# A change to a kernel

A Trainium2 kernel in Tile for eight cores. Each change is traced through the code before it is run; then its result is given, and at the end why.

## The inputs

From the reference program:

~~~python
D_MODEL = 1024
BATCH = 1
SEQ = 1024
DEPTH = 1
EPS = 1e-6
SSM_WIDTH = 512
SSM_GROUP = 16
SSM_GROUPS = SSM_WIDTH // SSM_GROUP
SSM_STATE = 64
DT_MIN = 1e-3
DT_MAX = 1e-1
NSA_HEADS = 8
NSA_KV_HEADS = 2
GQA_RATIO = NSA_HEADS // NSA_KV_HEADS
HEAD_DIM = 64
NSA_WIDTH = NSA_HEADS * HEAD_DIM
KV_WIDTH = NSA_KV_HEADS * HEAD_DIM
CMP_LEN = 32
CMP_STRIDE = 16
CMP_HIDDEN = 256
SLC_LEN = 64
N_SEL = 16
N_LOCAL = 2
WINDOW = 512
Q_BLOCK = 128
BIG = 1e4
REL_BUCKETS = 32
REL_MAX_DIST = 128
D_FF = -(-8 * D_MODEL // (3 * 256)) * 256
IN_SIZES = [SSM_WIDTH, NSA_WIDTH] + [KV_WIDTH] * 6 + [3 * NSA_HEADS, 2 * D_MODEL]
IN_COLS = sum(IN_SIZES)
IN_SPLITS = [int(v) for v in np.cumsum(IN_SIZES)[:-1]]
kernel_name = "hybrid_s5_nsa_gated_block"
~~~

The reference program's inputs, by name, type and shape, before any split over the cores:

~~~text
x: bfloat16 [1, 1024, 1024]
norm_mix_g: bfloat16 [1, 1024]
w_in: bfloat16 [1, 1024, 3864]
ssm_a_re: bfloat16 [1, 32, 64]
ssm_a_im: bfloat16 [1, 32, 64]
ssm_log_dt: bfloat16 [1, 32]
ssm_b_re: bfloat16 [1, 32, 64, 16]
ssm_b_im: bfloat16 [1, 32, 64, 16]
ssm_c_re: bfloat16 [1, 32, 16, 64]
ssm_c_im: bfloat16 [1, 32, 16, 64]
ssm_d: bfloat16 [1, 512]
ssm_w_glu: bfloat16 [1, 512, 512]
w_up_ssm: bfloat16 [1, 512, 1024]
cmp_pos_k: bfloat16 [1, 32, 64]
cmp_pos_v: bfloat16 [1, 32, 64]
cmp_w1_k: bfloat16 [1, 2048, 256]
cmp_w2_k: bfloat16 [1, 256, 64]
cmp_w1_v: bfloat16 [1, 2048, 256]
cmp_w2_v: bfloat16 [1, 256, 64]
rel_bias: bfloat16 [32, 8]
w_up_nsa: bfloat16 [1, 512, 1024]
w_out: bfloat16 [1, 1024, 1024]
norm_ffn_g: bfloat16 [1, 1024]
w_ffn_gate: bfloat16 [1, 1024, 2816]
w_ffn_up: bfloat16 [1, 1024, 2816]
w_ffn_down: bfloat16 [1, 2816, 1024]
norm_final_g: bfloat16 [1024]
~~~

## The kernel

This version passes the check below. Parts that the changes do not touch are left out, as marked.

~~~python
import math
import numpy as np
import ml_dtypes
import concourse.bass as bass
from concourse import mybir
BF = mybir.dt.bfloat16
F32 = mybir.dt.float32
AF = mybir.ActivationFunctionType
OP = mybir.AluOpType
AX = mybir.AxisListType
NEG = -1e30
TWO_PI = 2.0 * math.pi
# ... lines 13 to 48 left out
def kernel(tc, ins, outs):
    nc = tc.nc
    V, S, P, T, D = nc.vector, nc.scalar, nc.gpsimd, nc.tensor, nc.sync
# ... lines 52 to 77 left out
    d_f = nc.inline_tensor(f_cst, name="c_f32")
    with (
        tc.sbuf_pool(name="all", bufs=1) as kp,
        tc.tile_pool(name="dram", bufs=1, space=bass.MemoryType.DRAM) as dp,
        tc.psum_pool(name="psb", bufs=2) as pb,
        tc.psum_pool(name="pss", bufs=4) as pss,
    ):
        def big(nm):
            return pb.tile([128, 1024], F32, name=nm, tag="big")
        def sm(nm, dt=F32):
            return pss.tile([128, 512 if dt == F32 else 1024], dt, name=nm, tag="sm")
        plan = {"phase": 0.0, "tiles": []}
        def room(shape, dt, end, bufs=1):
            n = int(np.prod(shape[1:])) * (4 if dt == F32 else 2) * bufs
            n = (n + 31) // 32 * 32
            busy = sorted((o, o + s_) for o, s_, e_ in plan["tiles"] if e_ >= plan["phase"])
# ... lines 94 to 101 left out
        def sb(shape, dt, nm, end=9, bufs=1):
            off, n = room(shape, dt, end, bufs)
            assert off is not None, (nm, n, plan["phase"])
            plan["tiles"].append((off, n, end))
            return kp.tile(shape, dt, name=nm, offset=off, tag="at_" + nm, bufs=bufs)
# ... lines 107 to 109 left out
        kk = sb([128, 8, 3, 128], BF, "kk")
        vv = sb([128, 8, 131], BF, "vv")
        qq = sb([128, 8, 128], BF, "qq")
        uq = sb([64, 8, 128], BF, "uq")
        hg = sb([128, 8, 64], BF, "hg")
# ... lines 115 to 117 left out
        with tc.collective(replica_groups=GROUPS, shared_outs=[t_[:] for t_ in (kk, vv, qq, uq, hg, z, oall, fin)], sems=8) as cc:
            sems = list(cc.sems)
            def exchange(dst, src, **pattern):
                sem = sems.pop(0)
                inc = cc.remote_dma_broadcast_einops(dst, src, remote_sem=sem, **pattern)
                cc.wait_inc(sem, inc, acquire=[dst])
            def a2a(dst, src, pattern):
                exchange(dst, src, rearrange=pattern)
            chain = []
            def bulk(out, in_, depth=2):
                d_ = D.dma_start(out=out, in_=in_)
                if len(chain) >= depth:
                    tc.add_manual_dep(d_.ins, chain[-depth].ins.name, mybir.DependencyInfo(mybir.DependencyClass.Sync, mybir.DependencyReason.DATA), reason="bulk chain")
                chain.append(d_)
            D.dma_start(out=x[:], in_=ins["x"][0])
            cstt = sb([128, 824], BF, "cstt")
            D.dma_start(out=cstt[:], in_=d_cst[:, :])
            ident = cstt[:, 0:128]
            jmat = cstt[:, 128:256]
            h4 = cstt[:, 256:384]
            mask = cstt[:, 384:512]
            adm = cstt[:, 512:640]
# ... lines 140 to 187 stand in the diff
            S.activation(warm[:], mhalf[:], AF.Exp)
            def rstd_of(src, nm, junk):
                ss = sb([128, 1], F32, "ss_" + nm)
                S.activation(junk, src, AF.Square, accum_out=ss[:])
                ms = sb([128, 1], F32, "ms_" + nm)
                V.tensor_scalar(ms[:], ss[:], 1.0 / 1024, EPS, OP.mult, OP.add)
                r = sb([128, 1], F32, "r_" + nm)
                P.tensor_tensor(r[:], ms[:], mhalf[:], OP.pow)
                return r
            xn = sb([128, 1024], BF, "xn")
            r1 = rstd_of(x[:], "mix", xn[:])
            xv = x[:].rearrange("t (p k) -> t k p", k=8)
            gmb = gmix[:].unsqueeze(2).to_broadcast([128, 8, 128])
            psx = sm("ps_xT", BF)
            psv = psx[:].rearrange("p (k t) -> p k t", k=8)
# ... lines 203 to 209 stand in the diff
                V.tensor_tensor(prod[:, sl], psv[:, sl], gmb[:, sl], OP.mult)
                S.copy(hhi[:, sl], prod[:, sl])
                V.tensor_tensor(hlo[:, sl], prod[:, sl], hhi[:, sl], OP.subtract)
            r8 = sb([128, 1], F32, "r8")
            V.tensor_scalar(r8[:], r1[:], 0.125, None, OP.mult)
            wselt = sb([64, 4, 240], BF, "wselt", 2)
            D.dma_start(out=wselt[:], in_=d_w[0:64, :].rearrange("p (g c) -> p g c", g=4))
            w1bd = sb([128, 32, 128], BF, "w1bd", 3)
            P.memset(w1bd[0:64, :, 64:128], 0.0)
# ... lines 219 to 228 stand in the diff
            D.dma_start(out=gsel[:], in_=d_gs[bass.ds(pid * 128, 128), :])
            wbr = []
            for t in range(4):
                t_ = sb([128, 8, 512], BF, "wbr%d" % t, 4)
                for h in range(2):
                    bulk(t_[:, 4 * h:4 * h + 4], wr[:, 4 * h:4 * h + 4, 1816 + 512 * t:1816 + 512 * t + 512])
                wbr.append(t_)
            wglu = sb([128, 4, 512], BF, "wglu", 5)
            bulk(wglu[:], ins["ssm_w_glu"][0].rearrange("(k p) n -> p k n", p=128))
            wus = sb([128, 4, 1024], BF, "wus", 5)
            wun = sb([128, 4, 1024], BF, "wun", 5)
            wout = sb([128, 8, 1024], BF, "wout", 5)
            for t_, nm, n in ((wus, "w_up_ssm", 4), (wun, "w_up_nsa", 4), (wout, "w_out", 8)):
                v_ = ins[nm][0].rearrange("(k p) n -> p k n", p=128)
# ... lines 243 to 245 left out
            wgr = ins["w_ffn_gate"][0].rearrange("(p k) n -> p k n", k=8)
            wur = ins["w_ffn_up"][0].rearrange("(p k) n -> p k n", k=8)
            wdr = ins["w_ffn_down"][0].rearrange("(m p) n -> p m n", p=128)
            def ffn_loads():
                for c in range(11):
                    if c not in wgu:
                        if room([128, 2, 8, 256], BF, 9)[0] is None:
                            return
                        wgu[c] = sb([128, 2, 8, 256], BF, "wgu%d" % c, 6.1)
                        bulk(wgu[c][:, 0], wgr[:, :, 256 * c:256 * c + 256])
                        bulk(wgu[c][:, 1], wur[:, :, 256 * c:256 * c + 256])
                for c in range(11):
                    if c not in wdt:
                        if room([128, 2, 1024], BF, 9)[0] is None:
# ... lines 260 to 265 stand in the diff
                for k in range(8):
                    if hl == 0:
                        T.matmul(pkv1[:, 0:512], h_[:, k], wkv[:, k, 0:512], start=(k == 0), stop=False, skip_group_check=True)
                        T.matmul(pkv2[:, 0:280], h_[:, k], wkv[:, k, 512:792], start=(k == 0), stop=False, skip_group_check=True)
                    else:
                        T.matmul(pkv1[:, 256:384], h_[:, k], wkv[:, k, 256:384], start=False, stop=(k == 7), skip_group_check=True)
                        T.matmul(pkv2[:, 0:128], h_[:, k], wkv[:, k, 512:640], start=False, stop=(k == 7), skip_group_check=True)
            kx = [sb([128, 2, 128], BF, "kx%d" % t, 0) for t in range(3)]
            for t, pp, o_ in ((0, pkv1, 256), (1, pkv2, 0)):
                src = pp[:, o_:o_ + 128].rearrange("p (g c) -> p g c", g=2)
                V.tensor_scalar(kx[t][:, :, 0:64], src, r1[:], None, OP.mult)
                V.scalar_tensor_tensor(kx[t][:, :, 64:128], src, r1[:], kx[t][:, :, 0:64], OP.mult, OP.subtract)
            S.activation(kx[2][:].rearrange("p g (t c) -> p t g c", t=2), pkv1[:, 0:256].rearrange("p (t g c) -> p t g c", t=2, g=2), AF.Copy, scale=r1[:])
            ksend = sb([128, 8, 3, 128], BF, "ksend", 0)
            for g in range(2):
# ... lines 281 to 284 left out
                e_ = V.tensor_copy if g == 0 else S.copy
# ... lines 286 to 288 left out
            for t, pp, o_ in ((0, pkv1, 384), (1, pkv2, 128)):
                src = pp[:, o_:o_ + 128].rearrange("p (g c) -> p g c", g=2).unsqueeze(2).to_broadcast([128, 2, 4, 64])
                dst = vsend[:, :, 64 * t:64 * t + 64].rearrange("p (g r) c -> p g r c", g=2)
# ... lines 292 to 311 left out
            S.copy(qsend[:, 4:8], psqv[:, 4:8])
            a2a(qq[:], qsend[:], "R p S f -> S p R f")
            pu = sm("ps_u")
            for k in range(8):
                T.matmul(pu[:], hhi[:, k], wu_[:, k], start=(k == 0), stop=(k == 7))
            ux = sb([128, 512], BF, "ux", 0)
            V.tensor_scalar(ux[:], pu[:], r1[:], None, OP.mult)
            psut = sm("ps_ut", BF)
            for h in range(8):
                T.transpose(psut[0:64, 128 * h:128 * h + 128], ux[:, 64 * h:64 * h + 64], ident)
            usend = sb([64, 8, 128], BF, "usend", 0)
            psutv = psut[0:64, :].rearrange("p (s t) -> p s t", s=8)
# ... lines 324 to 350 stand in the diff
                    return sb(shape, dt, nm, 2)
                psa = sm("ps_a", BF)
                T.transpose(psa[:, 0:4], A4[:, 0:128], ident[0:4, 0:4])
                T.transpose(psa[:, 4:8], A4[:, 128:256], ident[0:4, 0:4])
                T.transpose(psa[:, 64:128], CC[:, 0:128], ident[0:64, 0:64])
                T.transpose(psa[:, 128:192], CC[:, 128:256], ident[0:64, 0:64])
                T.transpose(psa[:, 192:224], post[:], ident[0:32, 0:32])
# ... lines 358 to 360 left out
                Cb = sf([128, 4, 16], "Cb")
                V.tensor_copy(Ca[:].rearrange("p g c -> p (g c)"), psa[:, 64:128])
                V.tensor_scalar(Ca[64:128].rearrange("p g c -> p (g c)"), psa[64:128, 64:128], -1.0, None, OP.mult)
                V.tensor_scalar(Cb[:].rearrange("p g c -> p (g c)"), psa[:, 128:192], -1.0, None, OP.mult)
# ... lines 365 to 371 stand in the diff
                    if add:
                        V.tensor_scalar(k_[:], src, add, MAGIC, OP.add, OP.add)
                        V.tensor_scalar(k_[:], k_[:], MAGIC, None, OP.subtract)
                        V.scalar_tensor_tensor(dst, src, add, k_[:], OP.add, OP.subtract)
                    else:
                        V.tensor_scalar(k_[:], src, MAGIC, None, OP.add)
                        V.tensor_scalar(k_[:], k_[:], MAGIC, None, OP.subtract)
                        V.tensor_tensor(dst, src, k_[:], OP.subtract)
                rnd.n = 0
                dt_ = sf([128, 4], "dt_")
                S.activation(dt_[:], ldt[:], AF.Exp)
# ... lines 383 to 386 left out
                V.tensor_scalar(ft[:], ft[:], 1.0 / TWO_PI, None, OP.mult)
                NA_ = 4 * 16
                tn = sf([128, 4, 16], "tn")
                V.tensor_tensor(tn[:], ft[:].unsqueeze(2).to_broadcast([128, 4, 16]), ncst.unsqueeze(1).to_broadcast([128, 4, 16]), OP.mult)
# ... lines 391 to 414 stand in the diff
                mg = sf([128, 4, 16], "mg")
                V.tensor_tensor(mg[:], xx[:].unsqueeze(2).to_broadcast([128, 4, 16]), ncst.unsqueeze(1).to_broadcast([128, 4, 16]), OP.mult)
                S.activation(mg[:], mg[:], AF.Exp)
                th = sf([128, 4], "th")
                S.activation(th[:], xx[:], AF.Tanh, scale=0.5)
                R_ = sf([128, 4, 16], "R_")
                I_ = sf([128, 4, 16], "I_")
                V.tensor_tensor(R_[:], mg[:], sn[:, 1].rearrange("p (g n) -> p g n", g=4), OP.mult)
                V.tensor_tensor(I_[:], mg[:], sn[:, 0].rearrange("p (g n) -> p g n", g=4), OP.mult)
                ex = mg[:, :, 8]
                em1 = sf([128, 4], "em1")
                V.scalar_tensor_tensor(em1[:], ex, 1.0, th[:], OP.add, OP.mult)
# ... lines 427 to 463 left out
                def cplx(eng, nm, i0, n, a_, b_2, op):
                    o = sf([128, 4, n, 16], nm, BF)
                    plan["phase"] += 0.01
                    u1 = sb([128, 4, n, 16], F32, nm + "_t1", plan["phase"])
                    u2 = sb([128, 4, n, 16], F32, nm + "_t2", plan["phase"])
                    sh = [128, 4, n, 16]
                    eng.tensor_tensor(u1[:], R_[:, :, i0:i0 + n].unsqueeze(3).to_broadcast(sh), a_[:].unsqueeze(2).to_broadcast(sh), OP.mult)
                    eng.tensor_tensor(u2[:], I_[:, :, i0:i0 + n].unsqueeze(3).to_broadcast(sh), b_2[:].unsqueeze(2).to_broadcast(sh), OP.mult)
                    eng.tensor_tensor(o[:], u1[:], u2[:], op)
                    return o
                PB = cplx(V, "PB", 7, 8, bs, bx, OP.add)
                PBx = cplx(V, "PBx", 7, 8, bx, bs, OP.subtract)
                CA = cplx(V, "CA", 0, 16, Ca, Cb, OP.add)
                CB = cplx(V, "CB", 8, 8, Cb, Ca, OP.subtract)
                psp = sm("ps_pt", BF)
                PT = sf([128, 8, 128], "PT", BF)
                for g in range(4):
# ... lines 481 to 499 stand in the diff
                uqf = uq[:].rearrange("p r t -> p (r t)")
                uqs = uqf.rearrange("p (j s) -> p s j", s=8)
                psU = sm("ps_U")
                for g in range(4):
# ... lines 504 to 507 left out
                S.copy(U[:].rearrange("p g j -> p (g j)"), psU[:])
                psX = big("ps_X")
# ... lines 510 to 528 left out
                for g in range(4):
                    o = psY[:, 128 * g:128 * g + 128]
                    T.matmul(o, U[:, g], MT[:, g], start=True, stop=False)
                    T.matmul(o, Gc[:, g, 0:128], CA[:, g, 8:16].rearrange("p n c -> p (n c)"), start=False, stop=False)
                    T.matmul(o, Gs[:, g, 0:128], CB[:, g].rearrange("p n c -> p (n c)"), start=False, stop=True)
                y32 = sf([128, 512], "y32")
                S.copy(y32[:], psY[:])
                y2 = sf([128, 512], "y2")
                V.tensor_tensor(y2[:], y32[:], y32[:], OP.mult)
                V.tensor_scalar(y2[:], y2[:], 0.044715, 1.0, OP.mult, OP.add)
                V.tensor_tensor(y2[:], y2[:], y32[:], OP.mult)
                S.activation(y2[:], y2[:], AF.Tanh, scale=math.sqrt(2.0 / math.pi))
                V.tensor_scalar(y32[:], y32[:], 0.5, None, OP.mult)
                zsend = sb([128, 8, 64], BF, "zsend", 4)
                for g in range(4):
                    V.scalar_tensor_tensor(zsend[:, :, 16 * g:16 * g + 16], y2[:, 128 * g:128 * g + 128].rearrange("p (t c) -> p t c", t=8), 1.0,
# ... lines 545 to 563 stand in the diff
            V.tensor_tensor(hy[:], hy[:], hx[:], OP.mult)
            S.activation(hy[:], hy[:], AF.Tanh, scale=math.sqrt(2.0 / math.pi))
            V.tensor_scalar(hx[:], hx[:], 0.5, None, OP.mult)
# ... lines 567 to 701 stand in the diff
                p_ = sm("pt_" + nm, BF)
                o = sb([128, 4, 128], BF, nm, 9)
                for k in range(4):
                    T.transpose(p_[:, 128 * k:128 * k + 128], src[:, 128 * k:128 * k + 128], ident)
# ... lines 706 to 708 left out
            pgl = sm("pgl")
            for m in range(4):
                for k in range(4):
                    T.matmul(pgl[:, 128 * m:128 * m + 128], wglu[:, k, 128 * m:128 * m + 128], zT[:, k], start=(k == 0), stop=(k == 3))
            gl = sb([128, 512], BF, "gl", 9)
            S.activation(gl[:], pgl[:], AF.Tanh, scale=0.5)
# ... lines 715 to 739 stand in the diff
                for k in range(8):
                    T.matmul(pw[:, 512 * n:512 * n + 512], tT[:, k], wout[:, k, 512 * n:512 * n + 512], start=(k == 0), stop=(k == 7))
                V.scalar_tensor_tensor(x1[:, 512 * n:512 * n + 512], pw[:, 512 * n:512 * n + 512], 0.5, x[:, 512 * n:512 * n + 512], OP.mult, OP.add)
            gffn = sb([128, 8], BF, "gffn")
            D.dma_start(out=gffn[:], in_=ins["norm_ffn_g"][0].rearrange("(p k) -> p k", k=8))
            gfin = sb([128, 1024], BF, "gfin", 9)
            D.dma_start(out=gfin[:], in_=bass.AP(ins["norm_final_g"], 0, [[0, 128], [1, 1024]]))
            r2 = rstd_of(x1[:], "ffn", xn[:])
# ... lines 748 to 751 left out
            ps2 = sm("ps_h2", BF)
# ... lines 753 to 791 left out
~~~

## The check

Each version is built for the chip and then run in the instruction-level simulator with its race detector on. The run must end, and the outputs must be finite and agree with the reference within bounds. A version can fail by a data race, a semaphore race, a deadlock, NaN or inf, wrong values, a read of memory that it has not written, or a refusal by the build. The simulator fills memory that was never written with NaN and refuses most reads of bytes that still belong to an earlier tile. Tile gives a tile its slot at its first write; tiles of one tag take their slots in the order in which the code first writes them, while other ready work may be reordered; a deadlock over slots is found when the kernel is built.

## Change 1, to the kernel above

~~~diff
--- before.py
+++ after.py
@@ -140,48 +140,48 @@
             selc = cstt[:, 640:824]
             gmix = sb([128, 8], BF, "gmix")
             D.dma_start(out=gmix[:], in_=ins["norm_mix_g"][0].rearrange("(p k) -> p k", k=8))
+            A4 = sb([4, 256], BF, "A4", 1.9)
+            for t, nm in enumerate(["ssm_a_re", "ssm_a_im"]):
+                S.dma_start(out=A4[:, 128 * t:128 * t + 128].rearrange("p (a n) -> p a n", a=2),
+                            in_=bass.AP(ins[nm], 0, [[64, 4], [0, 2], [1, 64]]))
+            CC = sb([64, 256], BF, "CC", 1.9)
+            P.dma_start(out=CC[:, 64:192].rearrange("p (a n) -> p a n", a=2), in_=bass.AP(ins["ssm_c_im"], 0, [[64, 64], [0, 2], [1, 64]]))
+            P.dma_start(out=CC[:].rearrange("p (a n) -> p a n", a=4)[:, 0:4:3], in_=bass.AP(ins["ssm_c_re"], 0, [[64, 64], [0, 2], [1, 64]]))
+            ldt = sb([128, 4], BF, "ldt", 1.9)
+            S.dma_start(out=ldt[:], in_=bass.AP(ins["ssm_log_dt"], 0, [[0, 128], [1, 4]]))
+            fct = sb([128, 147], F32, "fct", 1.9)
+            S.dma_start(out=fct[:], in_=d_f[:, :])
+            ncst = fct[:, 0:16]
+            jrow = fct[:, 16:144]
             wr = ins["w_in"][0].rearrange("(p k) n -> p k n", k=8)
             wkv = sb([128, 8, 792], BF, "wkv", 0)
-            D.dma_start(out=wkv[:, 0:4], in_=wr[:, 0:4, 1024:1816])
-            D.dma_start(out=wkv[:, 4:8], in_=wr[:, 4:8, 1024:1816])
-            fct = sb([128, 147], F32, "fct", 1)
-            D.dma_start(out=fct[:], in_=d_f[:, :])
-            ncst = fct[:, 0:16]
-            jrow = fct[:, 16:144]
-            A4 = sb([4, 256], BF, "A4", 1)
-            for t, nm in enumerate(["ssm_a_re", "ssm_a_im"]):
-                D.dma_start(out=A4[:, 128 * t:128 * t + 128].rearrange("p (a n) -> p a n", a=2),
-                            in_=bass.AP(ins[nm], 0, [[64, 4], [0, 2], [1, 64]]))
-            ldt = sb([128, 4], BF, "ldt", 1)
-            D.dma_start(out=ldt[:], in_=bass.AP(ins["ssm_log_dt"], 0, [[0, 128], [1, 4]]))
-            wq = sb([128, 8, 512], BF, "wq", 0)
-            D.dma_start(out=wq[:], in_=wr[:, :, 512:1024])
-            Bs = sb([128, 4, 16], BF, "Bs", 1)
-            Bx = sb([128, 4, 16], BF, "Bx", 1)
+            for k in range(0, 8, 2):
+                D.dma_start(out=wkv[:, k:k + 2], in_=wr[:, k:k + 2, 1024:1816])
+            Bs = sb([128, 4, 16], BF, "Bs", 1.9)
+            Bx = sb([128, 4, 16], BF, "Bx", 1.9)
             bre = ins["ssm_b_re"][0].rearrange("g p c -> p g c")
             bim = ins["ssm_b_im"][0].rearrange("g p c -> p g c")
             P.dma_start(out=Bs[0:64], in_=bre)
             P.dma_start(out=Bs[64:128], in_=bim)
             P.dma_start(out=Bx[0:64], in_=bim)
             P.dma_start(out=Bx[64:128], in_=bre)
-            CC = sb([64, 256], BF, "CC", 1)
-            cre = ins["ssm_c_re"][0].rearrange("g c p -> (g c) p")
-            cim = ins["ssm_c_im"][0].rearrange("g c p -> (g c) p")
-            D.dma_start(out=CC[:, 64:192].rearrange("p (a n) -> p a n", a=2), in_=bass.AP(ins["ssm_c_im"], 0, [[64, 64], [0, 2], [1, 64]]))
-            D.dma_start(out=CC[:].rearrange("p (a n) -> p a n", a=4)[:, 0:4:3], in_=bass.AP(ins["ssm_c_re"], 0, [[64, 64], [0, 2], [1, 64]]))
             tab = sb([33, 1], BF, "tab", 0)
             V.memset(tab[:], NEG)
-            D.dma_start(out=tab[0:32, :], in_=ins["rel_bias"][:, :])
+            S.dma_start(out=tab[0:32, :], in_=ins["rel_bias"][:, :])
             oht = sb([33, 752], BF, "oht", 0)
             D.dma_start(out=oht[:], in_=d_oh[:, :])
-            wu_ = sb([128, 8, 512], BF, "wu_", 0)
-            D.dma_start(out=wu_[:], in_=wr[:, :, 0:512])
-            post = sb([32, 128], BF, "post", 1)
+            wq = sb([128, 8, 512], BF, "wq", 0)
+            for k in range(0, 8, 4):
+                D.dma_start(out=wq[:, k:k + 4], in_=wr[:, k:k + 4, 512:1024])
+            post = sb([32, 128], BF, "post", 1.9)
             D.dma_start(out=post[:, 0:64], in_=ins["cmp_pos_k"][0])
             D.dma_start(out=post[:, 64:128], in_=ins["cmp_pos_v"][0])
-            dvec = sb([128, 4], BF, "dvec", 1)
+            dvec = sb([128, 4], BF, "dvec", 1.9)
             for b in range(8):
                 D.dma_start(out=dvec[16 * b:16 * b + 16, :], in_=ins["ssm_d"][0].rearrange("(g c) -> c g", g=4))
+            wu_ = sb([128, 8, 512], BF, "wu_", 0)
+            for k in range(0, 8, 4):
+                D.dma_start(out=wu_[:, k:k + 4], in_=wr[:, k:k + 4, 0:512])
             mhalf = sb([128, 1], F32, "mhalf")
             V.memset(mhalf[:], -0.5)
             warm = sb([128, 1], F32, "warm")
@@ -203,7 +203,7 @@
             for k in range(8):
                 T.transpose(psv[:, k], xv[:, k], ident)
             prod = sb([128, 8, 128], F32, "prod", 0)
-            hhi = sb([128, 8, 128], BF, "hhi", 0)
+            hhi = sb([128, 8, 128], BF, "hhi", 4)
             hlo = sb([128, 8, 128], BF, "hlo", 0)
             for hh in range(2):
                 sl = slice(4 * hh, 4 * hh + 4)
@@ -219,10 +219,10 @@
             P.memset(w1bd[64:128, :, 0:64], 0.0)
             for t, nm in enumerate(["cmp_w1_k", "cmp_w1_v"]):
                 D.dma_start(out=w1bd[64 * t:64 * t + 64, :, 64 * t:64 * t + 64], in_=ins[nm][0].rearrange("(l d) h -> d l h", d=64))
-            w2r = sb([128, 4, 64], BF, "w2r", 0)
+            w2r = sb([128, 4, 64], BF, "w2r", 3)
             for t, nm in enumerate(["cmp_w2_k", "cmp_w2_v"]):
                 D.dma_start(out=w2r[64 * t:64 * t + 64], in_=ins[nm][0].rearrange("(r h) d -> h r d", h=64))
-            gsel = sb([128, 2], F32, "gsel", 0)
+            gsel = sb([128, 2], F32, "gsel", 3)
             d_gs = nc.inline_tensor(np.concatenate([np.tile(np.array([[1.0, 0.0]], np.float32), (4 * 128, 1)),
                                                     np.tile(np.array([[0.0, 1.0]], np.float32), (4 * 128, 1))]), name="c_gsel")
             pid = D.partition_id()
@@ -260,6 +260,21 @@
                             return
                         wdt[c] = sb([128, 2, 1024], BF, "wd%d" % c, 9)
                         bulk(wdt[c][:], wdr[:, 2 * c:2 * c + 2])
+            psr = big("ps_tab")
+            T.matmul(psr[0:1, 0:368], tab[:], oht[:, 0:368], start=True, stop=True)
+            T.matmul(psr[0:1, 512:896], tab[:], oht[:, 368:752], start=True, stop=True)
+            rows = sb([1, 752], BF, "rows", 0)
+            S.copy(rows[:, 0:368], psr[0:1, 0:368])
+            S.copy(rows[:, 368:752], psr[0:1, 512:896])
+            drow = dp.tile([1, 752], BF, name="drow")
+            P.dma_start(out=drow[:], in_=rows[:])
+            hk = sb([128, 256], BF, "hk", 4)
+            dra = drow[:]
+            P.dma_start(out=hk[:], in_=bass.AP(dra.tensor, dra.offset + 368, [[1, 128], [1, 256]]))
+            fz = sb([128, 128], BF, "fz", 4)
+            V.memset(fz[:], 0.0)
+            V.memset(fz[32:33, :], NEG)
+            P.dma_start(out=fz[0:16, :], in_=bass.AP(dra.tensor, dra.offset, [[16, 16], [1, 128]]))
             pkv1 = sm("ps_kv1")
             pkv2 = sm("ps_kv2")
             for hl, h_ in enumerate((hhi, hlo)):
@@ -324,27 +339,6 @@
             V.tensor_copy(usend[:, 0:4], psutv[:, 0:4])
             S.copy(usend[:, 4:8], psutv[:, 4:8])
             a2a(uq[:], usend[:], "R p S f -> S p R f")
-            psr = big("ps_tab")
-            T.matmul(psr[0:1, 0:368], tab[:], oht[:, 0:368], start=True, stop=True)
-            T.matmul(psr[0:1, 512:896], tab[:], oht[:, 368:752], start=True, stop=True)
-            rows = sb([1, 752], BF, "rows", 0)
-            S.copy(rows[:, 0:368], psr[0:1, 0:368])
-            S.copy(rows[:, 368:752], psr[0:1, 512:896])
-            drow = dp.tile([1, 752], BF, name="drow")
-            P.dma_start(out=drow[:], in_=rows[:])
-            hk = sb([128, 256], BF, "hk", 4)
-            dra = drow[:]
-            P.dma_start(out=hk[:], in_=bass.AP(dra.tensor, dra.offset + 368, [[1, 128], [1, 256]]))
-            fz = sb([128, 128], BF, "fz", 4)
-            V.memset(fz[:], 0.0)
-            V.memset(fz[32:33, :], NEG)
-            P.dma_start(out=fz[0:16, :], in_=bass.AP(dra.tensor, dra.offset, [[16, 16], [1, 128]]))
-            w2m = sb([128, 8, 192], BF, "w2m", 3)
-            V.memset(w2m[:], 0.0)
-            for g in range(2):
-                V.tensor_scalar(w2m[0:64, 4 * g:4 * g + 4, 0:64], w2r[0:64], gsel[0:64, g:g + 1], None, OP.mult)
-                V.tensor_scalar(w2m[0:64, 4 * g:4 * g + 4, 64:128], w2r[0:64], gsel[0:64, g:g + 1], None, OP.mult)
-                V.tensor_scalar(w2m[64:128, 4 * g:4 * g + 4, 128:192], w2r[64:128], gsel[64:128, g:g + 1], None, OP.mult)
             phase(1)
             if True:
                 def sf(shape, nm, dt=F32):
@@ -365,7 +359,7 @@
                 posT = sb([128, 32], BF, "posT", 3)
                 V.tensor_copy(posT[:], psa[:, 192:224])
                 are, aim = lam[:, 0:4], lam[:, 4:8]
-                def rnd(dst, src, add=0.0):
+                def rnd(dst, src, add=0.0, V=V):
                     k_ = sb(list(dst.shape), F32, "rk%d" % rnd.n, plan["phase"])
                     plan["phase"] += 0.01
                     rnd.n += 1
@@ -391,24 +385,28 @@
                 ang = sf([128, 2, 64], "ang")
                 tnf = tn[:].rearrange("p g n -> p (g n)")
                 rnd(ang[:, 0], tnf)
-                rnd(ang[:, 1], tnf, 0.25)
+                S.activation(ang[:, 1], ang[:, 0], AF.Abs)
+                hpi = sf([128, 1], "hpi")
+                P.memset(hpi[:], 0.5 * math.pi)
                 f8 = sf([128, 4], "f8")
                 V.tensor_scalar(f8[:], ft[:], 8.0, None, OP.mult)
                 f8r = sf([128, 4], "f8r")
                 rnd(f8r[:], f8[:])
                 tj = sf([128, 4, 128], "tj")
-                V.tensor_tensor(tj[:], f8r[:].unsqueeze(2).to_broadcast([128, 4, 128]), jrow.unsqueeze(1).to_broadcast([128, 4, 128]), OP.mult)
+                P.tensor_tensor(tj[:], f8r[:].unsqueeze(2).to_broadcast([128, 4, 128]), jrow.unsqueeze(1).to_broadcast([128, 4, 128]), OP.mult)
                 angj = sf([128, 2, 512], "angj")
                 tjf = tj[:].rearrange("p g n -> p (g n)")
-                rnd(angj[:, 0], tjf)
-                rnd(angj[:, 1], tjf, 0.25)
+                rnd(angj[:, 0], tjf, V=P)
+                S.activation(angj[:, 1], angj[:, 0], AF.Abs)
                 yr = sf([128, 8], "yr")
                 rnd(yr[:, 0:4], ft[:])
                 V.tensor_scalar(yr[:, 4:8], yr[:, 0:4], 0.5, None, OP.mult)
                 sn = sf([128, 2, 64], "sn")
-                S.activation(sn[:], ang[:], AF.Sin, scale=TWO_PI)
+                S.activation(sn[:, 0], ang[:, 0], AF.Sin, scale=TWO_PI)
+                S.activation(sn[:, 1], ang[:, 1], AF.Sin, scale=-TWO_PI, bias=hpi[:])
                 tjs = sf([128, 2, 512], "tjs")
-                S.activation(tjs[:], angj[:], AF.Sin, scale=TWO_PI)
+                S.activation(tjs[:, 0], angj[:, 0], AF.Sin, scale=TWO_PI)
+                S.activation(tjs[:, 1], angj[:, 1], AF.Sin, scale=-TWO_PI, bias=hpi[:])
                 s1 = sf([128, 8], "s1")
                 S.activation(s1[:], yr[:], AF.Sin, scale=TWO_PI)
                 sinT, cosT = tjs[:, 0], tjs[:, 1]
@@ -481,19 +479,20 @@
                     T.transpose(psp[:, 128 * g:128 * g + 128], PB[:, g].rearrange("p n c -> p (n c)"), ident)
                     T.transpose(psp[:, 512 + 128 * g:512 + 128 * g + 128], PBx[:, g].rearrange("p n c -> p (n c)"), ident)
                 V.tensor_copy(PT[:].rearrange("p a b -> p (a b)"), psp[:])
+                dv32 = sf([128, 4], "dv32")
+                V.tensor_copy(dv32[:], dvec[:])
+                dg = sf([128, 4, 128], "dg", BF)
+                for g in range(4):
+                    P.tensor_scalar(dg[:, g], ident, dv32[:, g:g + 1], None, OP.mult)
                 psm = sm("ps_m")
                 for g in range(4):
-                    T.matmul(psm[:, 128 * g:128 * g + 128], PB[:, g].rearrange("p n c -> p (n c)"),
-                             CA[:, g, 0:8].rearrange("p n c -> p (n c)"), start=True, stop=True)
-                MM = sf([128, 4, 128], "MM")
-                V.tensor_tensor(MM[:], psm[:].rearrange("p (g m) -> p g m", g=4), mask.unsqueeze(1).to_broadcast([128, 4, 128]), OP.mult)
+                    o = psm[:, 128 * g:128 * g + 128]
+                    T.matmul(o, dg[:, g], adm, start=True, stop=False)
+                    T.matmul(o, PB[:, g].rearrange("p n c -> p (n c)"), CA[:, g, 0:8].rearrange("p n c -> p (n c)"), start=False, stop=True)
                 MT = sf([128, 4, 128], "MT", BF)
-                dv32 = sf([128, 4], "dv32")
-                V.tensor_copy(dv32[:], dvec[:])
-                for g in range(4):
-                    V.scalar_tensor_tensor(MT[:, g], adm, dv32[:, g:g + 1], MM[:, g], OP.mult, OP.add)
+                V.tensor_tensor(MT[:], psm[:].rearrange("p (g m) -> p g m", g=4), mask.unsqueeze(1).to_broadcast([128, 4, 128]), OP.mult)
                 rho = sf([128, 4, 128], "rho")
-                V.tensor_copy(rho[:], mg[:, :, 15:16].to_broadcast([128, 4, 128]))
+                S.copy(rho[:], mg[:, :, 15:16].to_broadcast([128, 4, 128]))
                 V.memset(rho[:, :, 0:1], 0.0)
             if True:
                 phase(2)
@@ -545,19 +544,25 @@
                                            y32[:, 128 * g:128 * g + 128].rearrange("p (t c) -> p t c", t=8), OP.add, OP.mult)
             a2a(z[:], zsend[:], "R (S j) t f -> S (j t) R f")
             phase(3)
+            w2m = sb([128, 8, 192], BF, "w2m", 3)
+            P.memset(w2m[:], 0.0)
+            for g in range(2):
+                S.activation(w2m[0:64, 4 * g:4 * g + 4, 0:64], w2r[0:64], AF.Copy, scale=gsel[0:64, g:g + 1])
+                S.activation(w2m[0:64, 4 * g:4 * g + 4, 64:128], w2r[0:64], AF.Copy, scale=gsel[0:64, g:g + 1])
+                S.activation(w2m[64:128, 4 * g:4 * g + 4, 128:192], w2r[64:128], AF.Copy, scale=gsel[64:128, g:g + 1])
             psh = sm("ps_hb")
             for l in range(32):
                 T.matmul(psh[:, 0:1], w1bd[:, l], posT[:, l:l + 1], start=(l == 0), stop=(l == 31))
             hb = sb([128, 1], F32, "hb", 3)
             V.tensor_copy(hb[:], psh[:, 0:1])
-            kcv = sb([128, 1024], BF, "kcv", 3)
-            V.tensor_copy(kcv[:].rearrange("p (r f) -> p r f", r=8), kk[:, :, 2])
             psc = sm("ps_c")
             for l in range(32):
-                T.matmul(psc[:, 0:63], w1bd[:, l], kcv[:, l:l + 16 * 62 + 1:16], start=(l == 0), stop=(l == 31))
+                T.matmul(psc[:, 64 * (l // 16):64 * (l // 16) + 64], w1bd[:, l], kk[:, :, 2, l % 16:128:16], start=(l % 16 == 0), stop=(l % 16 == 15))
             hx = sb([128, 64], F32, "hx", 3)
             V.memset(hx[:], 0.0)
-            V.tensor_scalar(hx[:, 0:63], psc[:, 0:63], hb[:], None, OP.add)
+            hx1 = sb([128, 64], F32, "hx1", 3)
+            S.activation(hx1[:], psc[:, 0:64], AF.Identity, bias=hb[:])
+            V.tensor_tensor(hx[:, 0:63], psc[:, 65:128], hx1[:, 0:63], OP.add)
             hy = sb([128, 64], F32, "hy", 3)
             V.tensor_tensor(hy[:], hx[:], hx[:], OP.mult)
             V.tensor_scalar(hy[:], hy[:], 0.044715, 1.0, OP.mult, OP.add)
@@ -567,135 +572,126 @@
             hs = sb([128, 64], BF, "hs", 3)
             V.scalar_tensor_tensor(hs[:], hy[:], 1.0, hx[:], OP.add, OP.mult)
             exchange(hg[:], hs[:], repeat="R p f -> S p R f")
+            hgd = sb([128, 8, 2, 64], BF, "hgd", 3)
+            V.tensor_copy(hgd[:], hg[:].unsqueeze(2).to_broadcast([128, 8, 2, 64]))
             psk2 = sm("ps_kc")
             for r in range(8):
                 T.matmul(psk2[:, 0:64], w2m[:, r, 0:128], hg[:, r], start=(r == 0), stop=(r == 7))
             for r in range(8):
-                T.matmul(psk2[0:64, 64:128], hg[:, r], w2m[:, r, 128:192], start=(r == 0), stop=(r == 7))
-            kca = sb([128, 128], BF, "kca", 4)
-            kcb = sb([128, 128], BF, "kcb", 4)
-            V.memset(kca[:], 0.0)
-            V.memset(kcb[:], 0.0)
-            V.tensor_copy(kca[:, 0:63], psk2[:, 0:63])
-            V.tensor_tensor(kcb[0:64, 0:63], psk2[0:64, 0:63], kca[0:64, 0:63], OP.subtract)
-            vct = sb([128, 64], BF, "vct", 4)
+                T.matmul(psk2[:, 64:128], hgd[:, r].rearrange("p a n -> p (a n)"), w2m[:, r, 128:192], start=(r == 0), stop=(r == 7))
+            kct = sb([128, 64], BF, "kct", 4)
+            V.memset(kct[:], 0.0)
+            kch = sb([128, 64], BF, "kch", 4)
+            V.tensor_copy(kch[:, 0:63], psk2[:, 0:63])
+            V.tensor_copy(kct[0:64, 0:63], kch[0:64, 0:63])
+            V.tensor_tensor(kct[64:128, 0:63], psk2[64:128, 0:63], kch[64:128, 0:63], OP.subtract)
+            vct = sb([128, 2, 64], BF, "vct", 4)
             V.memset(vct[:], 0.0)
-            V.tensor_copy(vct[0:64, :], psk2[0:64, 64:128])
-            V.tensor_scalar(xn[:], x[:], r1[:], None, OP.mult)
-            xnv = xn[:].rearrange("t (p k) -> t k p", k=8)
-            psn = sm("ps_hT", BF)
-            psnv = psn[:].rearrange("p (k t) -> p k t", k=8)
-            for k in range(8):
-                T.transpose(psnv[:, k], xnv[:, k], ident)
-            hT = sb([128, 8, 128], BF, "hT", 4)
-            V.tensor_tensor(hT[:], psnv, gmb, OP.mult)
-            gT = sb([128, 16, 128], BF, "gT", 5)
+            V.tensor_copy(vct[0:64, 0], psk2[0:64, 64:128])
+            V.tensor_copy(vct[64:128, 1], psk2[64:128, 64:128])
+            r05 = sb([128, 1], F32, "r05")
+            V.tensor_scalar(r05[:], r1[:], 0.5, None, OP.mult)
+            gT = sb([128, 4, 512], BF, "gT", 5)
             def branch_gate(qd):
                 pg = sm("pg")
-                for e in range(4):
-                    for k in range(8):
-                        T.matmul(pg[:, 128 * e:128 * e + 128], wbr[qd][:, k, 128 * e:128 * e + 128], hT[:, k], start=(k == 0), stop=(k == 7))
-                S.activation(gT[:, 4 * qd:4 * qd + 4].rearrange("p m t -> p (m t)"), pg[:], AF.Tanh, scale=0.5)
-            ka, kb = [], []
-            for t in range(2):
-                a_ = sb([128, 1024], BF, "ka%d" % t, 4)
-                b_2 = sb([128, 1024], BF, "kb%d" % t, 4)
-                V.memset(b_2[64:128, :], 0.0)
-                V.tensor_copy(a_[0:64, :].rearrange("p (r f) -> p r f", r=8), kk[0:64, :, t])
-                V.tensor_copy(a_[64:128, :].rearrange("p (r f) -> p r f", r=8), kk[0:64, :, t])
-                V.tensor_copy(b_2[0:64, :].rearrange("p (r f) -> p r f", r=8), kk[64:128, :, t])
-                ka.append(a_)
-                kb.append(b_2)
+                for k in range(8):
+                    T.matmul(pg[:], hhi[:, k], wbr[qd][:, k], start=(k == 0), stop=(k == 7))
+                S.activation(gT[:, qd], pg[:], AF.Tanh, scale=r05[:])
+            qsw = sb([128, 8, 128], BF, "qsw", 4)
+            V.tensor_copy(qsw[0:64], qq[64:128])
+            V.tensor_copy(qsw[64:128], qq[0:64])
             gat = sb([128, 8, 3], F32, "gat", 4)
-            S.activation(gat[:], vv[:, :, 128:131], AF.Tanh, scale=0.5)
+            S.activation(gat[:, :, 2:3], vv[:, :, 128:129], AF.Tanh, scale=0.5)
+            S.activation(gat[:, :, 0:2], vv[:, :, 129:131], AF.Tanh, scale=0.5)
             V.tensor_scalar(gat[:], gat[:], 0.5, 0.5, OP.mult, OP.add)
             phase(4)
-            att = {}
             osend = sb([128, 8, 64], BF, "osend", 4)
-            if True:
-                st = {}
-                def atile(shape, dt, nm):
-                    n_, i_ = att.get(nm, (None, 0))
-                    if n_ is None:
-                        n_ = [sb(shape, dt, nm + str(b), 4) for b in range(3)]
-                    att[nm] = (n_, i_ + 1)
-                    return n_[i_ % 3]
-                for shape, dt, nm in (([128, 3], F32, "sums"), ([128, 3], F32, "maxes"), ([128, 1024], BF, "eP"), ([128, 1024], BF, "pT_"), ([128, 64], F32, "oo")):
-                    for _ in range(3):
-                        atile(shape, dt, nm)
-                ffn_loads()
-                def scores(ps, i, t, j0):
-                    for b0 in range(j0, i + 1, 4):
-                        b1 = min(b0 + 4, i + 1)
-                        o = ps[:, 128 * (b0 - j0):128 * (b1 - j0)]
-                        mms = [(o, qq[:, i], ka[t][:, 128 * b0:128 * b1]), (o, qq[:, i], kb[t][:, 128 * b0:128 * b1])]
-                        for j in range(b0, b1):
-                            oj = ps[:, 128 * (j - j0):128 * (j - j0) + 128]
-                            if j == i - 1 and j + 1 < b1:
-                                mms.append((ps[:, 128 * (j - j0):128 * (j - j0) + 256], jmat, hk[:, 0:256]))
-                            elif j == i - 1:
-                                mms.append((oj, jmat, hk[:, 0:128]))
-                            elif j == i and j == b0:
-                                mms.append((oj, jmat, hk[:, 128:256]))
-                            if t == 1 and i - j == 4:
-                                mms.append((oj, jmat, h4))
-                        for e, (o_, a, b) in enumerate(mms):
-                            T.matmul(o_, a, b, start=(e == 0), stop=(e == len(mms) - 1), skip_group_check=True)
-                def stage1(i, t):
-                    j0 = 0 if t == 0 else max(0, i - 4)
-                    n = i + 1 - j0
-                    if t == 0:
-                        st[i, "sum"] = atile([128, 3], F32, "sums")
-                        st[i, "m"] = atile([128, 3], F32, "maxes")
-                    sums, mx = st[i, "sum"], st[i, "m"]
-                    ps = big("pS")
-                    scores(ps, i, t, j0)
-                    V.tensor_reduce(mx[:, t:t + 1], ps[:, 0:128 * n], axis=AX.X, op=OP.max, negate=True)
-                    e_ = atile([128, 1024], BF, "eP")
-                    S.activation(e_[:, 0:128 * n], ps[:, 0:128 * n], AF.Exp, bias=mx[:, t:t + 1], accum_out=sums[:, t:t + 1])
-                    if t == 1:
-                        pc = sm("pC")
-                        T.matmul(pc[:, 0:128], qq[:, i], kca[:], start=True, stop=False)
-                        T.matmul(pc[:, 0:128], qq[:, i], kcb[:], start=False, stop=False)
-                        T.matmul(pc[:, 0:128], fz[:], selc[:, 56 - 8 * i:184 - 8 * i], start=False, stop=True)
-                        V.tensor_reduce(mx[:, 2:3], pc[:, 0:128], axis=AX.X, op=OP.max, negate=True)
-                        V.tensor_scalar(mx[:, 2:3], mx[:, 2:3], 1e20, None, OP.min)
-                        S.activation(e_[:, 128 * n:128 * n + 128], pc[:, 0:128], AF.Exp, bias=mx[:, 2:3], accum_out=sums[:, 2:3])
-                    st[i, t] = (e_, j0, n)
-                def stage2(i, t):
-                    e_, j0, n = st.pop((i, t))
-                    nn = n + t
-                    pt = sm("pT", BF)
-                    for e in range(nn):
-                        T.transpose(pt[:, 128 * e:128 * e + 128], e_[:, 128 * e:128 * e + 128], ident)
-                    pT_ = atile([128, 1024], BF, "pT_")
-                    if t == 0:
-                        S.copy(pT_[:, 0:128 * nn], pt[:, 0:128 * nn])
-                        st[i, "o"] = sm("pO")
-                    else:
-                        V.tensor_copy(pT_[:, 0:128 * nn], pt[:, 0:128 * nn])
-                    pO = st[i, "o"]
-                    for e in range(n):
-                        T.matmul(pO[:, 64 * t:64 * t + 64], pT_[:, 128 * e:128 * e + 128], vv[:, j0 + e, 64 * t:64 * t + 64], start=(e == 0), stop=(e == n - 1))
-                    if t == 1:
-                        T.matmul(pO[:, 128:192], pT_[:, 128 * n:128 * n + 128], vct[:], start=True, stop=True)
-                        sums = st[i, "sum"]
-                        V.tensor_scalar(sums[:], sums[:], 1e-30, None, OP.max)
-                        V.reciprocal(sums[:], sums[:])
-                        V.tensor_tensor(sums[:, 0:2], sums[:, 0:2], gat[:, i, 1:3], OP.mult)
-                        V.tensor_tensor(sums[:, 2:3], sums[:, 2:3], gat[:, i, 0:1], OP.mult)
-                        oo = atile([128, 64], F32, "oo")
-                        V.tensor_scalar(oo[:], pO[:, 0:64], sums[:, 0:1], None, OP.mult)
-                        V.scalar_tensor_tensor(oo[:], pO[:, 64:128], sums[:, 1:2], oo[:], OP.mult, OP.add)
-                        V.scalar_tensor_tensor(osend[:, i], pO[:, 128:192], sums[:, 2:3], oo[:], OP.mult, OP.add)
-                units = [(i, t) for i in range(8) for t in range(2)]
-                for u_, un in enumerate(units):
-                    stage1(*un)
-                    if u_ > 0:
-                        stage2(*units[u_ - 1])
-                    if u_ in (3, 6, 9, 12):
-                        branch_gate(u_ // 3 - 1)
-                stage2(*units[-1])
+            sums = sb([128, 8, 3], F32, "sums", 4)
+            mx = sb([128, 8, 3], F32, "mx", 4)
+            obuf = sb([128, 8, 192], F32, "obuf", 4)
+            eP = [sb([128, 1024], BF, "eP%d" % b, 4) for b in range(3)]
+            pTs = [sb([128, 1024], BF, "pTs%d" % b, 4) for b in range(3)]
+            eC = sb([128, 8, 64], BF, "eC", 4)
+            pCT = sb([128, 4, 128], BF, "pCT", 4)
+            ffn_loads()
+            pc = sm("pC")
+            for i in range(8):
+                o = pc[:, 64 * i:64 * i + 64]
+                T.matmul(o, qq[:, i], kct[:], start=True, stop=False)
+                T.matmul(o, qsw[:, i], kct[:], start=False, stop=False)
+                T.matmul(o, fz[:], selc[:, 56 - 8 * i:120 - 8 * i], start=False, stop=True)
+            V.tensor_reduce(mx[:, :, 2], pc[:].rearrange("p (i n) -> p i n", i=8), axis=AX.X, op=OP.max, negate=True)
+            V.tensor_scalar(mx[:, :, 2], mx[:, :, 2], 1e20, None, OP.min)
+            for i in range(8):
+                S.activation(eC[:, i], pc[:, 64 * i:64 * i + 64], AF.Exp, bias=mx[:, i, 2:3], accum_out=sums[:, i, 2:3])
+            ptc = sm("pTc", BF)
+            for i in range(4):
+                T.transpose(ptc[:, 128 * i:128 * i + 128], eC[:, 2 * i:2 * i + 2].rearrange("p a n -> p (a n)"), ident)
+            V.tensor_copy(pCT[:].rearrange("p a n -> p (a n)"), ptc[:, 0:512])
+            st = {}
+            def scores(ps, i, t, j0):
+                for b0 in range(j0, i + 1, 4):
+                    b1 = min(b0 + 4, i + 1)
+                    o = ps[:, 128 * (b0 - j0):128 * (b1 - j0)]
+                    mms = [(o, qq[:, i], kk[:, b0:b1, t]), (o, qsw[:, i], kk[:, b0:b1, t])]
+                    for j in range(b0, b1):
+                        oj = ps[:, 128 * (j - j0):128 * (j - j0) + 128]
+                        if j == i - 1 and j + 1 < b1:
+                            mms.append((ps[:, 128 * (j - j0):128 * (j - j0) + 256], jmat, hk[:, 0:256]))
+                        elif j == i - 1:
+                            mms.append((oj, jmat, hk[:, 0:128]))
+                        elif j == i and j == b0:
+                            mms.append((oj, jmat, hk[:, 128:256]))
+                        if t == 1 and i - j == 4:
+                            mms.append((oj, jmat, h4))
+                    for e, (o_, a, b) in enumerate(mms):
+                        T.matmul(o_, a, b, start=(e == 0), stop=(e == len(mms) - 1), skip_group_check=True)
+            def stage1(u, i, t):
+                j0 = 0 if t == 0 else max(0, i - 4)
+                n = i + 1 - j0
+                ps = big("pS")
+                scores(ps, i, t, j0)
+                V.tensor_reduce(mx[:, i, t:t + 1], ps[:, 0:128 * n], axis=AX.X, op=OP.max, negate=True)
+                e_ = eP[u % 3]
+                S.activation(e_[:, 0:128 * n], ps[:, 0:128 * n], AF.Exp, bias=mx[:, i, t:t + 1], accum_out=sums[:, i, t:t + 1])
+                st[i, t] = (e_, j0, n)
+            def stage2(u, i, t):
+                e_, j0, n = st.pop((i, t))
+                pt = sm("pT", BF)
+                for e in range(n):
+                    T.transpose(pt[:, 128 * e:128 * e + 128], e_[:, 128 * e:128 * e + 128], ident)
+                pT_ = pTs[u % 3]
+                if t == 0:
+                    S.copy(pT_[:, 0:128 * n], pt[:, 0:128 * n])
+                    st[i, "o"] = sm("pO")
+                else:
+                    V.tensor_copy(pT_[:, 0:128 * n], pt[:, 0:128 * n])
+                pO = st[i, "o"]
+                for e in range(n):
+                    T.matmul(pO[:, 64 * t:64 * t + 64], pT_[:, 128 * e:128 * e + 128], vv[:, j0 + e, 64 * t:64 * t + 64], start=(e == 0), stop=(e == n - 1))
+                if t == 1:
+                    T.matmul(pO[:, 128:192], pCT[:, i // 2], vct[:, i % 2], start=True, stop=True)
+                    S.copy(obuf[:, i], pO[:, 0:192])
+            def combine(i0):
+                sl = sums[:, i0:i0 + 4]
+                V.tensor_scalar(sl, sl, 1e-30, None, OP.max)
+                V.reciprocal(sl, sl)
+                V.tensor_tensor(sl, sl, gat[:, i0:i0 + 4], OP.mult)
+                ob = obuf[:, i0:i0 + 4].rearrange("p i (t c) -> p i t c", t=3)
+                V.tensor_tensor(ob, ob, sl.unsqueeze(3).to_broadcast([128, 4, 3, 64]), OP.mult)
+                V.tensor_tensor(ob[:, :, 0], ob[:, :, 0], ob[:, :, 1], OP.add)
+                V.tensor_tensor(osend[:, i0:i0 + 4], ob[:, :, 0], ob[:, :, 2], OP.add)
+            units = [(i, t) for i in range(7, -1, -1) for t in range(2)]
+            for u_, un in enumerate(units):
+                stage1(u_, *un)
+                if u_ > 0:
+                    stage2(u_ - 1, *units[u_ - 1])
+                if u_ == 8:
+                    combine(4)
+                if u_ in (1, 4, 7, 10):
+                    branch_gate(u_ // 3)
+            stage2(len(units) - 1, *units[-1])
+            combine(0)
             a2a(oall[:], osend[:], "R p S f -> S p R f")
             phase(5)
             def tok_t(src, nm):
@@ -715,25 +711,25 @@
             z2 = sb([128, 4, 128], BF, "z2", 9)
             V.scalar_tensor_tensor(z2[:].rearrange("p k t -> p (k t)"), gl[:], 1.0, zT[:].rearrange("p k t -> p (k t)"), OP.add, OP.mult)
             oT = tok_t(oall[:].rearrange("p r f -> p (r f)"), "oT")
+            ta = sb([128, 2, 512], F32, "ta", 9)
+            tb_ = sb([128, 2, 512], F32, "tb_", 9)
+            tt = sb([128, 2, 512], BF, "tt", 9)
+            for n in range(2):
+                pa = sm("pa")
+                for k in range(4):
+                    T.matmul(pa[:], z2[:, k], wus[:, k, 512 * n:512 * n + 512], start=(k == 0), stop=(k == 3))
+                V.scalar_tensor_tensor(ta[:, n], gT[:, n], 1.0, pa[:], OP.add, OP.mult)
             tT = sb([128, 8, 128], BF, "tT", 9)
-            ta = sb([128, 8, 128], F32, "ta", 9)
-            tb_ = sb([128, 8, 128], F32, "tb_", 9)
-            for h in range(2):
-                pa = sm("pa")
-                for e in range(4):
-                    m = 4 * h + e
-                    for k in range(4):
-                        T.matmul(pa[:, 128 * e:128 * e + 128], wus[:, k, 128 * m:128 * m + 128], z2[:, k], start=(k == 0), stop=(k == 3))
-                V.scalar_tensor_tensor(ta[:, 4 * h:4 * h + 4].rearrange("p k t -> p (k t)"), gT[:, 4 * h:4 * h + 4].rearrange("p k t -> p (k t)"), 1.0, pa[:], OP.add, OP.mult)
-            for h in range(2):
+            for n in range(2):
                 pn = sm("pn")
-                for e in range(4):
-                    m = 4 * h + e
-                    for k in range(4):
-                        T.matmul(pn[:, 128 * e:128 * e + 128], wun[:, k, 128 * m:128 * m + 128], oT[:, k], start=(k == 0), stop=(k == 3))
-                tbv = tb_[:, 4 * h:4 * h + 4].rearrange("p k t -> p (k t)")
-                V.scalar_tensor_tensor(tbv, gT[:, 8 + 4 * h:12 + 4 * h].rearrange("p k t -> p (k t)"), 1.0, pn[:], OP.add, OP.mult)
-                V.scalar_tensor_tensor(tT[:, 4 * h:4 * h + 4].rearrange("p k t -> p (k t)"), ta[:, 4 * h:4 * h + 4].rearrange("p k t -> p (k t)"), 0.5, tbv, OP.mult, OP.add)
+                for k in range(4):
+                    T.matmul(pn[:], oT[:, k], wun[:, k, 512 * n:512 * n + 512], start=(k == 0), stop=(k == 3))
+                V.scalar_tensor_tensor(tb_[:, n], gT[:, 2 + n], 1.0, pn[:], OP.add, OP.mult)
+                V.scalar_tensor_tensor(tt[:, n], ta[:, n], 0.5, tb_[:, n], OP.mult, OP.add)
+                ptt = sm("ptt", BF)
+                for k in range(4):
+                    T.transpose(ptt[:, 128 * k:128 * k + 128], tt[:, n, 128 * k:128 * k + 128], ident)
+                S.copy(tT[:, 4 * n:4 * n + 4].rearrange("p k t -> p (k t)"), ptt[:, 0:512])
             pw = big("pw")
             x1 = sb([128, 1024], F32, "x1", 9)
             for n in range(2):
~~~

### Trace

1. Hunks in order.
- Loads: `A4`, `ldt`, `fct`, `tab` move to the S queue and `CC` to P. `wkv`, `wq`, `wu_` load in pieces. Several ends go from 1 to 1.9.
- `hhi` end 0→4; `w2r`, `gsel` end 0→3.
- The `psr`/`drow`/`hk`/`fz` block moves ahead of `pkv1`; `w2m` moves to phase 3.
- `rnd` takes an engine; the cosine comes from `AF.Abs` and a bias `hpi`.
- `MT` is built from `dg` by accumulation in `psm`; `rho` moves to S.
- The compression matmul reads `kk` directly; `hx1` is new.
- `kct`, `kch`, `qsw` replace `kca`, `kcb`, `ka`, `kb`; `hgd` is new and `vct` becomes [128, 2, 64]. Attention runs from i=7 down with batched compressed scores and `combine`.
- Gates and the merge become token-major, with transposes through `ptt`.

2. Loads. `wkv` pieces k=0,2,4,6 cover 0:8; `wq` and `wu_` pieces 0:4 and 4:8 cover 0:8. `CC` columns 64:192 come from `ssm_c_im`, and blocks `0:4:3` are 0:64 and 192:256, so all 256 columns are written. None of the moved loads transposes, so the S queue is allowed; the Trainium skill limits only transpose to HWDGE and cast to SWDGE, and these same sources loaded without a cast on D before. `cre` and `cim` vanish; the `CC` loads use `bass.AP` and need neither.

3. Lifetimes. Does `jrow` outlive the phase bumps? `rnd` adds 0.01 a call and `cplx` 0.01 a call, far below 0.9, so end 1.9 covers `fct` and `dvec` until phase 2. `hhi` is last read in `branch_gate`, phase 4, and its end is 4. `w2r` and `gsel` are read in phase 3 with end 3. `gT` has end 5 and is read in phase 5.

4. Moved table block. `psr` needs `tab` and `oht`, both loaded above it. Its matmuls write columns 0:368 in one bank and 512:896 in the next; `big` is 4 KiB, two banks. `hk` reads up to 368+127+255 = 750, below 752. `drow` is filled by `P.dma_start(out=drow[:], in_=rows[:])` and read by two later P DMAs. The queue alone would not order them (the Trainium skill, on DMA, says that two DMAs through one engine are not ordered). The AP is built from the `drow` tile's own tensor, so the dependency is recorded on that tile and a wait is made. Nothing in this block needs an exchange, so moving it ahead adds no cycle through one.

5. Cosine. `rnd(ang[:, 0], tnf)` leaves values in [-0.5, 0.5]. Then `scale=-TWO_PI, bias=hpi[:]` gives sin(π/2 − 2π|x|) = cos(2πx), with argument in [-π/2, π/2]. `hpi` is memset before its readers. `rnd(..., V=P)` with add 0 takes the else path: three SBUF operations in fp32 with `k_` stored between them. P touches no PSUM here.

6. `MT`. `dg[:, g]` is `ident` scaled per partition, a diagonal, so `dg.T @ adm` scales row p of `adm` by d[p], as the old `scalar_tensor_tensor` did. `dvec` is already bf16, so `dg` loses nothing. Group g=0 starts and stops on columns 0:128, then g=1 clears the bank's bits; group 0 is complete by then, so nothing is lost. The `mask` multiply now also covers the `adm` term. Does the mask keep `adm`? Their constants are left out. The causal block product has its s=t term, and a skip term lies on that diagonal, which the mask has to keep as 1. This cannot be closed further from the printed lines. The new P operations read `ident` and `dv32` in SBUF only.

7. Compression. Block n needs tokens 16n+l, l=0..31. For l=0, `kk[:, :, 2, 0:128:16]` gives eight per rank, 64 columns, token 16j at column j. For l=17, the offset is 1 and block n needs column n+1, stored at 64+n+1. `psc[:, 65:128]` plus `hx1[:, 0:63]` is exactly that for n=0..62. Starts fall at l=0 and l=16, the first group stopping at l=15. The moving operand is three-dimensional against a flat 64-column output; element order agrees (r, then j). The add takes one PSUM and one SBUF input. `hx` column 63 stays zero from its memset.

8. `w2m` is memset on P, then six S writes fill disjoint blocks, scaled by `gsel` at matching start partitions 0 and 64. `hgd` duplicates `hg`, so `psk2[:, 64:128]` holds V on both partition halves. `vct[0:64, 0]` and `vct[64:128, 1]` are filled; the other halves are zero by memset. `kct` holds high parts on 0:64 and residual on 64:128; column 63 is zero by memset, and `kch` column 63 is never read.

9. Scores. `kk` carries high over residual. `qq·kk` gives hi·hi + lo·lo and `qsw·kk` the two cross terms, a superset of the old sum. For i=7: b0=0 and b0=4 write columns 0:512 and 512:1024, one bank each, first matmul with start over all of it. For i=0: one 128-column block. Window i=7: j0=3, n=5, b0=3 and 7 give 0:512 and 512:640. `qsw` is written whole in two copies.

10. Compressed branch. `selc[:, 56 - 8 * i:120 - 8 * i]` is 56:120 at i=0 and 0:64 at i=7, inside 184. Relative column n−8i=7 ends past the last query of the block, so column 63 at i=7 is the same masked column as n=7 at i=0. Dropped columns 64:128 lie later still and gave exp zero. A fully masked row has its negated max capped at 1e20, giving zero sums, lifted by 1e-30. Transposing `eC` pairs puts even i on partitions 0:64, odd on 64:128; `vct[:, i % 2]` selects that half, and the zero half removes the neighbour.

11. Loop order. u=0 is (7,0), u=7 is (4,1). At u=8, `stage2(7, 4, 1)` precedes `combine(4)`, so i=4..7 are all in `obuf`. After the last stage2, (0,1), comes `combine(0)`. Gates at u=1,4,7,10 give 0,1,2,3. `eP[u % 3]` is consumed one unit later. `gat` columns 0,1,2 now match selected, window, compressed in `sums` and `obuf`.

12. Slots. Tag `sm` has four. At most `pO` for the current i, two `pT` and a `pg` overlap; each `pT` and `pg` is freed by a copy or activation not waiting on a later `sm` tile, and `pO` by a copy that does wait on the later t=1 `pT`, for which the four slots leave room. `pc` and `ptc` end before the loop's need. The `big` tag alternates `pS`, each freed by `AF.Exp`. No cycle appears.

13. Gate and merge. `hhi` lacks the norm factor; `scale=r05[:]` with tokens on partitions supplies 0.5·r1. `gT[:, 0:2]` serves the SSM half, `gT[:, 2 + n]` the NSA half, as the old 8-chunk split. `pa` is 128 by 512 fp32, one bank. `ptt` transposes have even unit-step counts, and `tT[:, 4n+k]` meets `wout[:, 4n+k]`.

14. Space. `kcv`, `ka`, `kb`, `hT`, `MM` go; `obuf`, `tt`, `qsw` come. `tt` adds 2 KiB in phase 5, after `wbr` (32 KiB) and the phase-4 tiles expire. The total cannot be formed from the printed lines.

15. Weighing. No fault was found. The riskiest new access is `kk[:, :, 2, l % 16:128:16]` with its one-column shift, closed by `psc[:, 65:128], hx1[:, 0:63]`. What remains is the hidden `mask` diagonal, unseen allocation, and the flat-output matmul shapes. The forecast is that the check is met.

Verdict before the run: it passes the check (chance of passing: 82 in 100).

### Result

The version passed the check.

## Why change 1 passed

A near version deadlocked:

~~~text
concourse.bass_interp.DeadlockException: Deadlock detected!
Tile r05_738 (needed by I-739, InstTensorScalarPtr from kernel.py::593) is waiting for a slot of tag 'at_r05' of pool 'all' (bufs=1); live tiles on the bytes of that tag's free slots: I__437.
Tile CA_t2_491 (needed by I-493, InstTensorTensor from kernel.py::469) is waiting for a slot of tag 'at_CA_t2' of pool 'all' (bufs=1); live tiles on the bytes of that tag's free slots: dvec_154.
Tile kct_728 (needed by I-729, InstMemset from kernel.py::583) is waiting for a slot of tag 'at_kct' of pool 'all' (bufs=1); live tiles on the bytes of that tag's free slots: R__436.
[cut]
~~~

From that version to this one (the hunks that bear on the fault; 2 others are left out):

~~~diff
--- before.py
+++ after.py
@@ -174,8 +174,8 @@
             for k in range(0, 8, 4):
                 D.dma_start(out=wq[:, k:k + 4], in_=wr[:, k:k + 4, 512:1024])
-            post = sb([32, 128], BF, "post", 1)
+            post = sb([32, 128], BF, "post", 1.9)
             D.dma_start(out=post[:, 0:64], in_=ins["cmp_pos_k"][0])
             D.dma_start(out=post[:, 64:128], in_=ins["cmp_pos_v"][0])
-            dvec = sb([128, 4], BF, "dvec", 1)
+            dvec = sb([128, 4], BF, "dvec", 1.9)
             for b in range(8):
                 D.dma_start(out=dvec[16 * b:16 * b + 16, :], in_=ins["ssm_d"][0].rearrange("(g c) -> c g", g=4))
@@ -220,8 +220,8 @@
             for t, nm in enumerate(["cmp_w1_k", "cmp_w1_v"]):
                 D.dma_start(out=w1bd[64 * t:64 * t + 64, :, 64 * t:64 * t + 64], in_=ins[nm][0].rearrange("(l d) h -> d l h", d=64))
-            w2r = sb([128, 4, 64], BF, "w2r", 0)
+            w2r = sb([128, 4, 64], BF, "w2r", 3)
             for t, nm in enumerate(["cmp_w2_k", "cmp_w2_v"]):
                 D.dma_start(out=w2r[64 * t:64 * t + 64], in_=ins[nm][0].rearrange("(r h) d -> h r d", h=64))
-            gsel = sb([128, 2], F32, "gsel", 0)
+            gsel = sb([128, 2], F32, "gsel", 3)
             d_gs = nc.inline_tensor(np.concatenate([np.tile(np.array([[1.0, 0.0]], np.float32), (4 * 128, 1)),
                                                     np.tile(np.array([[0.0, 1.0]], np.float32), (4 * 128, 1))]), name="c_gsel")
~~~

The easiest place to break was the declared lifetime of the early tiles. `room` counts a tile as busy only while `e_ >= plan["phase"]`, and `rnd` and `cplx` each raise `plan["phase"]` by 0.01 inside phase 1. A tile with end 1 therefore counts as free after the first bump, although `V.tensor_copy(dv32[:], dvec[:])` stands after all four `cplx` calls.

The near version declares `dvec = sb([128, 4], BF, "dvec", 1)`. Its message says `CA_t2_491` waits for bytes on which `dvec_154` is live. `CA_t2` is written before the `dv32` copy in the code, so its slot waits on a reader that comes later. What holds that copy back is not printed. `kct_728` waiting on `R__436` and `r05_738` on `I__437` are likely consequences: `R_` and `I_` are read by `cplx`.

End 1.9 keeps `dvec` busy through every printed bump; phase 2 ends it. The rule comes from the printed `room` line, the pair from the message. Ends 3 on `w2r` and `gsel` match their new readers in phase 3; the shown message names neither. The earlier passing kernel also had `dvec` at end 1 with the late read; likely its placement left those bytes alone, but the placement lines are left out.

On a chip. No chip run of this version is shown, and a pass in the simulator leaves that open.

The trace in hindsight. Step 3 decided it: it asked whether end 1.9 outlives the bumps and closed `dvec`, `w2r` and `gsel`. The printed bumps are four `rnd` and four `cplx` calls, 0.08 in all, below 0.9. One clause is false, though nothing turns on it: step 2 says that only transpose and cast are tied to a kind of queue, but the skill's DMA page ties accumulation to SWDGE as well; none of the moved loads accumulates. Step 15, however, ranked `kk[:, :, 2, l % 16:128:16]` as riskiest, while the near version failed on lifetimes; step 12 examined only the PSUM tags for cycles. The result settles the open doubts of steps 6, 14 and 15 for this check: the `mask` diagonal, the space, and the matmul shapes. Steps 6 and 14 rested partly on left-out lines, the constants and the allocator, and said so.

To carry over. Where tiles are placed by a declared end phase and helpers advance that phase in small steps, compare each tile's end with the phase value at its last read, especially when a change moves the reader or the tile's allocation order.
